# A change to a kernel

A Trainium2 kernel in Tile for eight cores. Each change is traced through the code before it is run; then its result is given, and at the end why.

## The inputs

From the reference program:

~~~python
D_MODEL = 1024
BATCH = 1
SEQ = 512
DEPTH = 1
GRID_W = 64
CTX_LEN = 256
CONV_W = 1024
CONV_K = 3
N_HEADS = 16
HEAD_DIM = 64
ATTN_W = N_HEADS * HEAD_DIM
WIN_ROWS_MAX = 8
WIN_COLS = 16
ROPE_BASE = 10000.0
EPS = 1e-6
N_BRANCH = 2
IN_SIZES = [CONV_W] * 4 + [ATTN_W] * 4 + [D_MODEL] * N_BRANCH
IN_COLS = sum(IN_SIZES)
K_OFF = 4 * CONV_W + ATTN_W
V_END = 4 * CONV_W + 3 * ATTN_W
kernel_name = "hybrid_gated_conv_neighbourhood_attn_block"
_drawn_inputs = setup_float32
def setup_float32(seed: int = 0) -> dict:
    key = jax.random.key(0)
    ks = jax.random.split(key, 16)
    f32 = jnp.float32
    nrm = lambda k, shape, s: jax.random.normal(k, shape, f32) * s
    return {
        "x": nrm(ks[0], (BATCH, SEQ, D_MODEL), 1.0),
        "c": nrm(ks[1], (BATCH, D_MODEL), 1.0),
        "ctx": nrm(ks[2], (BATCH, CTX_LEN, D_MODEL), 1.0),
        "c_ctx": nrm(ks[3], (D_MODEL,), 1.0),
        "w_mod": nrm(ks[4], (DEPTH, D_MODEL, 3 * D_MODEL), D_MODEL ** -0.5),
        "b_mod": nrm(ks[5], (DEPTH, 3 * D_MODEL), 0.02),
        "pre_g": 1.0 + nrm(ks[6], (DEPTH, D_MODEL), 0.05),
        "post_g": 1.0 + nrm(ks[7], (DEPTH, D_MODEL), 0.05),
        "w_in": nrm(ks[8], (DEPTH, D_MODEL, IN_COLS), D_MODEL ** -0.5),
        "conv_w": nrm(ks[9], (DEPTH, CONV_K, CONV_W), CONV_K ** -0.5),
        "conv_b": nrm(ks[10], (DEPTH, CONV_W), 0.02),
        "rpb": nrm(ks[11], (DEPTH, N_HEADS, 2 * WIN_ROWS_MAX - 1, 2 * WIN_COLS - 1), 0.1),
        "w_out_conv": nrm(ks[12], (DEPTH, CONV_W, D_MODEL), CONV_W ** -0.5),
        "w_out_attn": nrm(ks[13], (DEPTH, ATTN_W, D_MODEL), ATTN_W ** -0.5),
        "w_o": nrm(ks[14], (DEPTH, D_MODEL, D_MODEL), D_MODEL ** -0.5),
    }
def setup_float32(seed=0):
    import zlib
    import numpy as np
    out = dict(_drawn_inputs(seed))
    spreads = {}
    factors = {'conv_b': 8.0, 'rpb': 8.0}
    for name, (base, spread) in spreads.items():
        noise = np.random.default_rng([zlib.crc32(name.encode()), seed]).standard_normal(out[name].shape)
        drawn = base * np.exp(spread * noise) if base else spread * noise
        out[name] = __import__('jax').numpy.asarray(drawn.astype(out[name].dtype))
    for name, factor in factors.items():
        out[name] = (out[name] * factor).astype(out[name].dtype)
    return out
def setup_inputs():
    return {k: jnp.asarray(v).astype(jnp.bfloat16) for k, v in setup_float32(0).items()}
~~~

## The kernel

This version passes the check below.

~~~python
import numpy as np
import concourse.bass as bass
from concourse import mybir
from concourse.libnrt import PhysicalAddress, get_dma_mask_from_physical, logical_to_physical_core_id
from concourse.kernels.custom_comms.operand import DstId, remote_transfer
AL = ("core_a", "core_b", "hbm")
BF = mybir.dt.bfloat16
F32 = mybir.dt.float32
ACTF = mybir.ActivationFunctionType
ALU = mybir.AluOpType
AX = mybir.AxisListType
NEG = -1.0e30
def input_shard_spec():
    return {
        "w_mod": (None, None, AL),
        "b_mod": (None, AL),
        "conv_w": (None, None, AL),
        "conv_b": (None, AL),
        "rpb": (None, AL, None, None),
    }
def _const_tables():
    import ml_dtypes
    ident = np.eye(128, dtype=np.float32)
    rot = np.zeros((128, 128), np.float32)
    for h in range(2):
        for q in range(2):
            o = h * 64 + q * 32
            for i in range(16):
                rot[o + 16 + i, o + i] = -1.0
                rot[o + i, o + 16 + i] = 1.0
    gg, rr, jj = np.meshgrid(np.arange(8), np.arange(8), np.arange(8), indexing="ij")
    t = (rr * 64 + gg * 8 + jj).reshape(-1)
    inv = 10000.0 ** (-np.arange(0, 32, 2, dtype=np.float32) / 32)
    ar = (t // 64).astype(np.float32)[:, None] * inv
    ac = (t % 64).astype(np.float32)[:, None] * inv
    ang = np.concatenate([ar, ar, ac, ac], axis=-1).T
    ang = np.concatenate([ang, ang], axis=0)
    sel = np.zeros((8, 16, 2, 8, 8), np.float32)
    for r in range(8):
        for m in range(16):
            sel[r, 15 - m, m // 8, r, m % 8] = 1.0
    cs = np.concatenate([ident, rot, sel.reshape(128, 128)], axis=1)
    trig = np.concatenate([np.cos(ang), np.sin(ang)], axis=1)
    mask = np.full((2, 8, 8, 3, 32), NEG, np.float32)
    for ty, i in enumerate((0, 1, 3)):
        for m in range(16):
            c = 16 * i + m
            s = min(max(c - 8, 0), 48)
            for x in range(32):
                kc = 16 * i - 8 + x
                if 0 <= kc < 64 and s <= kc < s + 16:
                    mask[m // 8, :, m % 8, ty, x] = 0.0
    mask = mask.reshape(128, 96)
    pair = np.zeros((128, 128), np.float32)
    for i in range(128):
        pair[i, i % 32 :: 32] = 1.0
    b = ml_dtypes.bfloat16
    return cs.astype(b), trig.astype(b), mask.astype(b), pair
def kernel(tc, ins, outs):
    nc = tc.nc
    out = outs[0]
    G = [list(range(8))]
    cs_np, trig_np, mask_np, pair_np = _const_tables()
    cs_d = nc.inline_tensor(cs_np, name="c_cs")
    trig_d = nc.inline_tensor(trig_np, name="c_trig")
    mask_d = nc.inline_tensor(mask_np, name="c_mask")
    pair_d = nc.inline_tensor(pair_np, name="c_pair")
    mm = nc.tensor.matmul
    from contextlib import ExitStack
    with ExitStack() as es:
        P = es.enter_context(tc.sbuf_pool(name="persist", bufs=1))
        W = es.enter_context(tc.sbuf_pool(name="work", bufs=2))
        PS = es.enter_context(tc.psum_pool(name="ps", bufs=2))
        ET = mybir.EngineType
        es.enter_context(tc.manual_schedule(engines={ET.PE, ET.Activation, ET.DVE, ET.Pool, ET.SP}))
        def acc():
            return PS.tile([128, 512], F32, name="acc", tag="acc", bufs=2)
        def sbank(shape=(128, 512), dt=F32):
            return PS.tile(list(shape), dt, name="s", tag="s", bufs=4)
        mod = P.tile([128, 8, 6], F32, name="mod")
        uar = P.tile([128, 8, 64], BF, name="uar")
        gr = P.tile([128, 8, 2, 64], BF, name="gr")
        ubr = P.tile([128, 8, 64], BF, name="ubr")
        fin = P.tile([128, 2, 8, 256], BF, name="fin")
        cc = es.enter_context(tc.collective(replica_groups=G, shared_outs=[mod[:], uar[:], gr[:], ubr[:], fin[:]], sems=6))
        sems = list(cc.sems)
        def exchange(dst, src, **pattern):
            r0 = sems.pop(0)
            inc = cc.remote_dma_broadcast_einops(dst, src, remote_sem=r0, **pattern)
            cc.wait_inc(r0, inc, acquire=[dst])
        SYNC = mybir.DependencyInfo(mybir.DependencyClass.Sync, mybir.DependencyReason.DATA)
        NOSYNC = mybir.DependencyInfo(mybir.DependencyClass.NoSync, mybir.DependencyReason.DATA)
        packa = P.tile([16, 128], BF, name="packa")
        packc = P.tile([4, 128], BF, name="packc")
        pack = P.tile([11, 128], BF, name="pack")
        cs = P.tile([128, 384], BF, name="cs")
        ident, rot, sel = cs[:, 0:128], cs[:, 128:256], cs[:, 256:384]
        xs = P.tile([128, 6, 1024], BF, name="xs")
        xg = ins["x"][0].rearrange("(r t j) c -> t r j c", r=8, t=4)
        cr = ins["ctx"][0].rearrange("(t p) c -> t p c", p=128)
        wm = P.tile([128, 8, 384], BF, name="wm")
        wmr = ins["w_mod"][0].rearrange("(k p) c -> p k c", p=128)
        def load_x(t):
            nc.sync.dma_start(out=xs[:, t, :], in_=xg[t])
        wv = ins["w_in"][0].rearrange("(k p) (j c) -> p k j c", p=128, j=10)
        wt = {}
        late_loads = []
        def load_w(j, ks=(0, 8)):
            if j not in wt:
                wt[j] = P.tile([128, 8, 128], BF, name=f"w{j}")
            return nc.sync.dma_start(out=wt[j][:, ks[0] : ks[1], :], in_=wv[:, ks[0] : ks[1], j, bass.ds(pid * 128, 128)])
        eps = P.tile([128, 1], F32, name="eps")
        nc.vector.memset(eps[:], 1e-6)
        act0 = P.tile([128, 1], F32, name="act0")
        nc.scalar.activation(act0[:], eps[:], ACTF.Tanh)
        nc.scalar.dma_start(out=packa[0:8, :], in_=ins["c"][0, :].rearrange("(k p) -> k p", p=128))
        nc.scalar.dma_start(out=packa[8:16, :], in_=ins["c_ctx"][:].rearrange("(k p) -> k p", p=128))
        nc.scalar.dma_start(out=pack[8:11, :], in_=ins["b_mod"][0, :].rearrange("(k p) -> k p", p=128))
        nc.scalar.dma_start(out=pack[0:8, :], in_=ins["pre_g"][0, :].rearrange("(k p) -> k p", p=128))
        nc.gpsimd.dma_start(out=cs[:], in_=cs_d[:])
        load_x(0)
        load_x(1)
        nc.sync.dma_start(out=wm[:, 0:4, :], in_=wmr[:, 0:4, :])
        nc.sync.dma_start(out=wm[:, 4:8, :], in_=wmr[:, 4:8, :])
        load_x(2)
        load_x(3)
        pid = nc.sync.partition_id()
        load_w(5, (0, 4))
        late_loads.append(load_w(5, (4, 8)))
        load_w(4)
        T = P.tile([16, 30, 32], BF, name="T")
        nc.vector.memset(T[:], 0.0)
        wz = P.tile([128, 512], BF, name="wz")
        nc.vector.memset(wz[:], 0.0)
        r_ = ins["rpb"][0]
        src = bass.AP(tensor=r_.tensor, offset=0, ap=[[1, 8], [31, 30], [1, 24]])
        nc.gpsimd.dma_start(out=T[0:8, :, 8:32], in_=src)
        nc.gpsimd.dma_start(out=T[8:16, :, 0:24], in_=src)
        nc.gpsimd.dma_start(out=packc[0:3, :], in_=ins["conv_w"][0])
        nc.gpsimd.dma_start(out=packc[3:4, :], in_=ins["conv_b"][:])
        mask = P.tile([128, 3, 32], BF, name="mask")
        nc.gpsimd.dma_start(out=mask[:], in_=mask_d[:].rearrange("p (a c) -> p a c", a=3))
        trig = P.tile([128, 2, 512], BF, name="trig")
        cosT, sinT = trig[:, 0, :], trig[:, 1, :]
        nc.sync.dma_start(out=xs[:, 4, :], in_=cr[0])
        load_w(6)
        nc.sync.dma_start(out=xs[:, 5, :], in_=cr[1])
        nc.sync.dma_start(out=trig[:], in_=trig_d[:].rearrange("p (a b) -> p a b", a=2))
        pg = P.tile([128, 256], BF, name="pg")
        pgs = ins["post_g"][0]
        nc.sync.dma_start(out=pg[:], in_=bass.AP(tensor=pgs.tensor, offset=0, ap=[[256, 4], [0, 32], [1, 256]]))
        for j in (7, 1, 2, 3, 0):
            load_w(j)
        wg = P.tile([128, 8, 256], BF, name="wg")
        gv = ins["w_in"][0].rearrange("(k p) c -> p k c", p=128)
        nc.sync.dma_start(out=wg[:], in_=gv[:, :, bass.ds(pid * 256 + 8192, 256)])
        pair = P.tile([128, 128], F32, name="pair")
        nc.sync.dma_start(out=pair[:], in_=pair_d[:])
        wo, big = {}, []
        for nm in ("w_out_conv", "w_out_attn", "w_o"):
            wo[nm] = P.tile([128, 8, 1024], BF, name=nm)
            src = ins[nm][0].rearrange("(k p) c -> p k c", p=128)
            for q in range(4):
                d_ = nc.sync.dma_start(out=wo[nm][:, 2 * q : 2 * q + 2, :], in_=src[:, 2 * q : 2 * q + 2, :])
                if len(big) >= 3:
                    tc.add_manual_dep(d_.ins, big[-3].ins.name, SYNC, reason="keep the queues short for the exchanges")
                big.append(d_)
        xo = P.tile([128, 2, 256], BF, name="xo")
        for ph in range(2):
            nc.sync.dma_start(out=xo[:, ph, :], in_=ins["x"][0, bass.ds(pid * 64 + 32 * ph, 32), :].rearrange("t (q c) -> q t c", q=4))
        mhalf = P.tile([128, 8], F32, name="mhalf")
        nc.vector.memset(mhalf[:], -0.5)
        def after(op, *prev):
            for p_ in prev:
                tc.add_manual_dep(op.ins, p_.ins.name, NOSYNC, reason="order")
        wps = acc()
        def warm(n):
            for _ in range(n):
                mm(wps[:], wz[:, 0:128], wz[:], start=True, stop=True)
        hT = P.tile([128, 8, 768], BF, name="hT")
        junk = P.tile([128, 1024], BF, name="junk")
        junk2 = P.tile([128, 1024], BF, name="junk2")
        def square(dst, t, eng):
            if eng == "a":
                nc.scalar.activation(junk[:], xs[:, t, :], ACTF.Square, scale=1.0 / 32.0, accum_out=dst)
            else:
                nc.vector.scalar_tensor_tensor(junk2[:], xs[:, t, :], 1.0 / 1024.0, xs[:, t, :], op0=ALU.mult, op1=ALU.mult, accum_out=dst)
        def rstd(ssq, n=2, other=None):
            se = W.tile([128, n], F32, name="se", bufs=4)
            if other is None:
                nc.vector.tensor_scalar(se[:], ssq, 1e-6, None, op0=ALU.add)
            else:
                nc.vector.scalar_tensor_tensor(se[:], ssq, 1e-6, other, op0=ALU.add, op1=ALU.add)
            rs = W.tile([128, n], F32, name="rs", bufs=4)
            nc.gpsimd.tensor_tensor(rs[:], se[:], mhalf[:, 0:n], op=ALU.pow)
            return rs
        def normed(t, rs):
            xn = W.tile([128, 1024], BF, name="xn", bufs=4)
            nc.vector.tensor_scalar(xn[:], xs[:, t, :], rs, None, op0=ALU.mult)
            return xn
        warm(7)
        pk_ps = PS.tile([128, 32], BF, name="pk_ps", tag="o", bufs=1)
        nc.tensor.transpose(pk_ps[:, 0:16], packa[:], ident[0:16, 0:16])
        cola = P.tile([128, 16], F32, name="cola")
        nc.vector.tensor_copy(cola[:], pk_ps[:, 0:16])
        nc.gpsimd.memset(fin[:], 0.0)
        ssq0 = W.tile([128, 2], F32, name="ssq", bufs=3)
        ssq1 = W.tile([128, 1], F32, name="ssq1")
        square(ssq0[:, 0:1], 0, "a")
        square(ssq0[:, 1:2], 1, "v")
        tc0 = W.tile([128, 16], F32, name="tc0")
        nc.scalar.activation(tc0[:], cola[:], ACTF.Tanh, scale=0.5)
        square(ssq1[:, 0:1], 2, "a")
        ssq3 = W.tile([128, 2], F32, name="ssq", bufs=3)
        nc.scalar.activation(junk[:, 0:512], xs[:, 3, 0:512], ACTF.Square, scale=1.0 / 32.0, accum_out=ssq3[:, 0:1])
        silu2 = P.tile([128, 16], BF, name="silu2")
        nc.vector.scalar_tensor_tensor(silu2[:], tc0[:], 1.0, cola[:], op0=ALU.add, op1=ALU.mult)
        rs0 = rstd(ssq0[:])
        warm(7)
        pb_ps = PS.tile([128, 16], BF, name="pb_ps", tag="o", bufs=1)
        nc.tensor.transpose(pb_ps[:, 0:11], pack[:], ident[0:11, 0:11])
        cols = P.tile([128, 11], F32, name="cols")
        nc.vector.tensor_copy(cols[:], pb_ps[:, 0:11])
        xt_ps = [sbank((128, 2, 512), BF) for i in range(4)]
        def x_tr(t, xn):
            for k in range(8):
                dst = xt_ps[k // 2][:, k % 2, 128 * t : 128 * t + 128].rearrange("p (g r j) -> p r g j", g=2, r=8)
                nc.tensor.transpose(dst, xn[:, 128 * k : 128 * k + 128], ident)
        xn0, xn1 = normed(0, rs0[:, 0:1]), normed(1, rs0[:, 1:2])
        rs2 = rstd(ssq1[:], 1)
        sl = silu2[:].rearrange("p (t k) -> p k t", t=2)
        mod_ps = PS.tile([128, 3, 2], F32, name="mod_ps", tag="o", bufs=1)
        for j in range(3):
            for k in range(8):
                mod_mm = mm(mod_ps[:, j, :], wm[:, k, 128 * j : 128 * j + 128], sl[:, k, :], start=(k == 0), stop=(k == 7))
        x_tr(0, xn0)
        x_tr(1, xn1)
        modl = P.tile([128, 3, 2], F32, name="modl")
        dm = nc.vector.scalar_tensor_tensor(modl[:], mod_ps[:], 0.5, cols[:, 8:11].unsqueeze(2).to_broadcast([128, 3, 2]), op0=ALU.mult, op1=ALU.add)
        nc.vector.scalar_tensor_tensor(junk2[:, 0:512], xs[:, 3, 512:1024], 1.0 / 1024.0, xs[:, 3, 512:1024], op0=ALU.mult, op1=ALU.mult, accum_out=ssq3[:, 1:2])
        for d in late_loads:
            tc.add_manual_dep(d.ins, dm.ins.name, SYNC, reason="keep the queues short for the exchange")
        exchange(mod[:], modl[:].rearrange("p a b -> p (a b)"), repeat="R p f -> S p R f")
        modv = mod[:].rearrange("p r (j t) -> p (r j) t", t=2)
        rs3 = rstd(ssq3[:, 0:1], 1, ssq3[:, 1:2])
        xn2 = normed(2, rs2[:])
        xn3 = normed(3, rs3[:])
        warm(2)
        x_tr(2, xn2)
        x_tr(3, xn3)
        Tb = P.tile([128, 2, 8, 32], BF, name="Tb")
        Tv = T[:].rearrange("p (h d) x -> p h d x", h=2)
        for r in range(8):
            nc.gpsimd.dma_start(out=Tb[16 * r : 16 * r + 16], in_=Tv[:, :, 7 - r : 15 - r, :])
        sfac = P.tile([128, 2, 8], F32, name="sfac")
        for t in range(2):
            nc.vector.scalar_tensor_tensor(sfac[:, t, :], modv[:, 8:16, t], 1.0, cols[:, 0:8], op0=ALU.add, op1=ALU.mult)
        def modulate(a, b, t, srcs, plan):
            for k, e in plan:
                if e == "a":
                    nc.scalar.activation(hT[:, k, a:b], srcs[k], ACTF.Identity, scale=sfac[:, t, k : k + 1], bias=modv[:, k, t : t + 1])
                else:
                    nc.vector.tensor_scalar(hT[:, k, a:b], srcs[k], sfac[:, t, k : k + 1], modv[:, k, t : t + 1], op0=ALU.mult, op1=ALU.add)
        K_ORDER = (0, 2, 1, 4, 3, 5, 6, 7)
        modulate(0, 512, 0, [xt_ps[k // 2][:, k % 2, :] for k in range(8)], [(k, "a" if k in (2, 3, 6) else "v") for k in K_ORDER])
        gtb = P.tile([128, 8], BF, name="gtb")
        nc.vector.tensor_copy(gtb[:], modv[:, 16:24, 0])
        pc_ps = PS.tile([128, 8], BF, name="pc_ps", tag="o", bufs=1)
        nc.tensor.transpose(pc_ps[:, 0:4], packc[:], ident[0:4, 0:4])
        cwh = P.tile([128, 4], F32, name="cwh")
        nc.vector.tensor_scalar(cwh[:], pc_ps[:, 0:4], 0.5, None, op0=ALU.mult)
        def proj(j, a=None, ks=range(8)):
            a = a or acc()
            for k in ks:
                mm(a[:], wt[j][:, k, :], hT[:, k, 0:512], start=(k == 0), stop=(k == 7))
            return a
        kT = P.tile([128, 512], BF, name="kT")
        qT = P.tile([128, 512], BF, name="qT")
        ka, qa = acc(), acc()
        LAG = 4
        for n in range(8 + LAG):
            for a, j, m in ((ka, 5, n), (qa, 4, n - LAG)):
                if 0 <= m < 8:
                    mm(a[:], wt[j][:, K_ORDER[m], :], hT[:, K_ORDER[m], 0:512], start=(m == 0), stop=(m == 7))
        ssqc = W.tile([128, 2], F32, name="ssq", bufs=3)
        square(ssqc[:, 0:1], 4, "a")
        ct_ps = [sbank((128, 4, 256), BF) for i in range(2)]
        def ctx_tr(t, xn):
            for k in range(8):
                nc.tensor.transpose(ct_ps[k // 4][:, k % 4, 128 * (t - 4) : 128 * (t - 4) + 128], xn[:, 128 * k : 128 * k + 128], ident)
        lins = [W.tile([128, 512], BF, name="lin") for _ in range(2)]
        nc.scalar.mul(lins[0][:], ka[:], 1.0)
        square(ssqc[:, 1:2], 5, "a")
        rsc = rstd(ssqc[:])
        xn4, xn5 = normed(4, rsc[:, 0:1]), normed(5, rsc[:, 1:2])
        nc.scalar.mul(lins[1][:], qa[:], 0.125)
        def rot_mm(lin):
            rp = sbank()
            mm(rp[:], rot, lin[:], start=True, stop=True)
            return rp
        def rope(dst, lin, rp):
            t1 = W.tile([128, 512], BF, name="t1")
            nc.vector.tensor_mul(t1[:], lin[:], cosT)
            t2 = W.tile([128, 512], BF, name="t2")
            nc.vector.tensor_mul(t2[:], rp[:], sinT)
            nc.vector.tensor_add(dst[:], t1[:], t2[:])
        vv = P.tile([128, 6, 128], BF, name="vv")
        va = sbank()
        def v_blk(blk):
            for k in range(8):
                mm(va[:, 128 * blk : 128 * blk + 128], hT[:, k, 128 * blk - 64 : 128 * blk + 64], wt[6][:, k, :], start=(k == 0), stop=(k == 7))
        v_blk(1)
        v_blk(2)
        rpk = rot_mm(lins[0])
        rope(kT, lins[0], rpk)
        v_blk(3)
        rpq = rot_mm(lins[1])
        rope(qT, lins[1], rpq)
        for k in range(8):
            for e, g in ((0, 7), (64, 0)):
                mm(va[e : e + 64, 0:128], hT[:, k, 64 * g : 64 * g + 64], wt[6][:, k, :], start=(k == 0), stop=(k == 7))
        nc.scalar.mul(vv[:, 0:4, :].rearrange("p b c -> p (b c)"), va[:], 0.5)
        szb = P.tile([128, 512], BF, name="szb")
        zb = proj(7)
        tz = W.tile([128, 512], BF, name="tz")
        nc.scalar.activation(tz[:], zb[:], ACTF.Tanh, scale=0.5)
        ctx_tr(4, xn4)
        ctx_tr(5, xn5)
        modulate(512, 768, 1, [ct_ps[k // 4][:, k % 4, :] for k in range(8)], [(k, "a" if k in (4, 5, 6) else "v") for k in (0, 4, 1, 2, 5, 3, 6, 7)])
        cg = proj(1)
        bp = PS.tile([128, 2, 8, 32], F32, name="bp", tag="tp", bufs=1)
        for h in range(2):
            mm(bp[:, h], sel, Tb[:, h], start=True, stop=True)
        brs = []
        for h in range(2):
            braw = W.tile([128, 4, 8, 8], BF, name="braw")
            nc.scalar.copy(braw[:], bp[:, h].rearrange("p r (g j) -> p g r j", g=4))
            brs.append(braw)
        bias = P.tile([128, 2, 3, 4, 64], BF, name="bias")
        for ty in range(3):
            for h in range(2):
                mk = mask[:, ty, :].rearrange("p (g o j) -> p g o j", g=4, o=1).to_broadcast([128, 4, 8, 8])
                nc.gpsimd.tensor_tensor(bias[:, h, ty].rearrange("p g (r j) -> p g r j", r=8), brs[h][:], mk, op=ALU.add)
        nc.vector.scalar_tensor_tensor(szb[:], tz[:], 1.0, zb[:], op0=ALU.add, op1=ALU.mult)
        cgs = W.tile([128, 512], BF, name="cgs")
        nc.scalar.copy(cgs[:], cg[:])
        ca = acc()
        for n, k in enumerate((0, 4, 1, 2, 5, 3, 6, 7)):
            mm(ca[:, 0:256], wt[5][:, k, :], hT[:, k, 512:768], start=(n == 0), stop=(n == 7))
        gm = sbank((128, 256))
        for b in range(2):
            for q in range(4):
                mm(gm[32 * q : 32 * q + 32, 128 * b : 128 * b + 128], gtb[:, 2 * q + b : 2 * q + b + 1].to_broadcast([128, 32]), ident, start=True, stop=True)
        kcT = P.tile([128, 256], BF, name="kcT")
        for blk in range(2):
            for k in range(8):
                mm(ca[:, 256 + 128 * blk : 384 + 128 * blk], hT[:, k, 512 + 128 * blk : 640 + 128 * blk], wt[6][:, k, :], start=(k == 0), stop=(k == 7))
        gp = P.tile([128, 256], BF, name="gp")
        nc.vector.tensor_mul(gp[:], gm[:], pg[:])
        nc.scalar.copy(kcT[:], ca[:, 0:256])
        nc.scalar.mul(vv[:, 4:6, :].rearrange("p b c -> p (b c)"), ca[:, 256:512], 0.5)
        ub = P.tile([128, 8, 64], BF, name="ub")
        ubv = ub[:].rearrange("p r (g j) -> p r g j", g=8)
        gv3 = lambda a: a.rearrange("p (g r j) -> p g r j", g=8, r=8)
        nat = lambda a: a.rearrange("p (r g j) -> p g r j", g=8, r=8)
        edge_p = {}
        for i in (0, 3):
            for h in range(2):
                e = P.tile([128, 512], BF, name=f"ep{i}{h}")
                nc.gpsimd.memset(e[:, 0:64] if i == 0 else e[:, 448:512], 0.0)
                edge_p[i, h] = e
        hs = [slice(64 * h, 64 * h + 64) for h in range(2)]
        class Tile_:
            def __init__(s, i):
                s.i = i
                s.g0, s.g1 = max(2 * i - 1, 0), min(2 * i + 3, 8)
                s.nw = 64 * (s.g1 - s.g0)
                s.ty = (0, 1, 1, 2)[i]
                s.wlo = {0: 64, 3: 256}.get(i, 0)
                s.clo = 0 if i == 3 else 256
                s.lo, s.hi = min(s.wlo, s.clo), max(s.wlo + s.nw, s.clo + 256)
                s.vblk = [(0, 1, 4, 5), (1, 2, 4, 5), (2, 3, 4, 5), (4, 5, 3, 0)][i]
                s.q = slice(128 * i, 128 * i + 128)
            def scores(s):
                gk = 1 if s.i == 0 else 0
                s.S = [sbank() for _ in range(2)]
                w = slice(s.wlo, s.wlo + s.nw)
                for h in range(2):
                    mm(s.S[h][:, w], ident, bias[:, h, s.ty].rearrange("p a b -> p (a b)")[:, 64 * gk : 64 * gk + s.nw], start=True, stop=False)
                for h in range(2):
                    mm(s.S[h][:, w], qT[hs[h], s.q], kT[hs[h], 64 * s.g0 : 64 * s.g1], start=False, stop=True)
                for h in range(2):
                    mm(s.S[h][:, s.clo : s.clo + 256], qT[hs[h], s.q], kcT[hs[h], :], start=True, stop=True)
                s.p, s.sm = [], []
                for h in range(2):
                    nmx = W.tile([128, 1], F32, name="nmx", bufs=4)
                    nc.vector.tensor_reduce(nmx[:], s.S[h][:, s.lo : s.hi], axis=AX.X, op=ALU.max, negate=True)
                    p = W.tile([128, 512], BF, name="p", bufs=4)
                    sm = W.tile([128, 1], F32, name="sm", bufs=4)
                    nc.scalar.activation(p[:, s.lo : s.hi], s.S[h][:, s.lo : s.hi], ACTF.Exp, bias=nmx[:], accum_out=sm[:])
                    s.p.append(p)
                    s.sm.append(sm)
            def normalise(s):
                s.pn = []
                for h in range(2):
                    rc = W.tile([128, 1], F32, name="rc", bufs=4)
                    nc.vector.reciprocal(rc[:], s.sm[h][:])
                    pn = edge_p.get((s.i, h)) or W.tile([128, 512], BF, name="pn", bufs=4)
                    nc.vector.tensor_scalar(pn[:, s.lo : s.hi], s.p[h][:, s.lo : s.hi], rc[:], None, op0=ALU.mult)
                    s.pn.append(pn)
            def flip(s):
                s.tp = PS.tile([128, 2, 4, 128], BF, name="tp", tag="tp", bufs=1)
                s.pt = W.tile([128, 2, 4, 128], BF, name="pt", bufs=2)
                for h in range(2):
                    for b in range(4):
                        nc.tensor.transpose(s.tp[:, h, b, :], s.pn[h][:, 128 * b : 128 * b + 128], ident)
                nc.vector.tensor_copy(s.pt[:, 0], s.tp[:, 0])
                nc.scalar.copy(s.pt[:, 1], s.tp[:, 1])
            def values(s):
                o = PS.tile([128, 128], F32, name="o", tag="o", bufs=1)
                for b, vb in enumerate(s.vblk):
                    for h in range(2):
                        mm(o[hs[h], :], vv[:, vb, hs[h]], s.pt[:, h, b, :], start=(b == 0), stop=(b == 3))
                g = 2 * s.i
                nc.vector.tensor_mul(ubv[:, :, g : g + 2].rearrange("p r g j -> p g r j"), o[:].rearrange("p (g r j) -> p g r j", g=2, r=8), szb[:, s.q].rearrange("p (g r j) -> p g r j", g=2, r=8))
        u = P.tile([128, 514], BF, name="u")
        nc.gpsimd.memset(u[:, 0:1], 0.0)
        nc.gpsimd.memset(u[:, 513:514], 0.0)
        gs = P.tile([128, 8, 2, 64], BF, name="gs")
        def gate_piece(t):
            ga = acc()
            for k in range(8):
                mm(ga[:], wg[:, k, 128 * t : 128 * t + 128], hT[:, k, 0:512], start=(k == 0), stop=(k == 7))
            gt_ = W.tile([128, 512], F32, name="gt_")
            nc.scalar.activation(gt_[:], ga[:], ACTF.Tanh, scale=0.5)
            return gt_
        def gate_affine(t, gt_):
            nc.gpsimd.tensor_scalar(gs[:, :, t, :].rearrange("p s (g j) -> p g s j", g=8), gv3(gt_[:]), 0.5, 0.5, op0=ALU.mult, op1=ALU.add)
        def a2a(dst, src):
            exchange(dst, src, rearrange="R p S f -> S p R f")
        q_ = [Tile_(i) for i in range(4)]
        q_[0].scores()
        xi = proj(2)
        q_[0].normalise()
        q_[1].scores()
        za = proj(3)
        nc.vector.tensor_mul(nat(u[:, 1:513]), gv3(xi[:]), gv3(cgs[:]))
        q_[1].normalise()
        q_[0].flip()
        cv0 = W.tile([128, 512], F32, name="cv0", bufs=1)
        nc.gpsimd.tensor_scalar(cv0[:], u[:, 0:512], cwh[:, 0:1], cwh[:, 3:4], op0=ALU.mult, op1=ALU.add)
        cv1 = W.tile([128, 512], F32, name="cv1", bufs=1)
        nc.gpsimd.tensor_scalar(cv1[:], u[:, 1:513], cwh[:, 1:2], None, op0=ALU.mult)
        c01 = W.tile([128, 512], F32, name="c01", bufs=1)
        nc.gpsimd.tensor_tensor(c01[:], cv0[:], cv1[:], op=ALU.add)
        cv2 = W.tile([128, 512], F32, name="cv2", bufs=1)
        nc.gpsimd.tensor_scalar(cv2[:], u[:, 2:514], cwh[:, 2:3], None, op0=ALU.mult)
        cv = W.tile([128, 512], F32, name="cv", bufs=1)
        nc.gpsimd.tensor_tensor(cv[:], c01[:], cv2[:], op=ALU.add)
        q_[2].scores()
        bg = proj(0, ks=range(4))
        q_[1].flip()
        ta = W.tile([128, 512], BF, name="ta")
        nc.scalar.activation(ta[:], za[:], ACTF.Tanh, scale=0.5)
        q_[0].values()
        q_[2].normalise()
        sza = W.tile([128, 512], BF, name="sza")
        nc.vector.scalar_tensor_tensor(sza[:], ta[:], 1.0, za[:], op0=ALU.add, op1=ALU.mult)
        q_[3].scores()
        proj(0, bg, range(4, 8))
        q_[1].values()
        q_[2].flip()
        q_[3].normalise()
        bz = W.tile([128, 512], BF, name="bz")
        nc.vector.tensor_mul(nat(bz[:]), gv3(bg[:]), gv3(sza[:]))
        ua = P.tile([128, 512], BF, name="ua")
        nc.vector.tensor_mul(ua[:], cv[:], bz[:])
        a2a(uar[:], ua[:].rearrange("p (s f) -> p s f", s=8))
        gate_affine(0, gate_piece(0))
        q_[2].values()
        q_[3].flip()
        gt1 = gate_piece(1)
        q_[3].values()
        a2a(ubr[:], ub[:])
        gate_affine(1, gt1)
        a2a(gr[:].rearrange("p a b c -> p a (b c)"), gs[:].rearrange("p a b c -> p a (b c)"))
        ya = acc()
        for ob in range(8):
            for cb in range(8):
                mm(ya[:, 64 * ob : 64 * ob + 64], wo["w_out_conv"][:, cb, 128 * ob : 128 * ob + 128], uar[:, cb, :], start=(cb == 0), stop=(cb == 7))
        m1 = P.tile([128, 8, 64], BF, name="m1")
        nc.vector.tensor_mul(m1[:], ya[:].rearrange("p (a b) -> p a b", a=8), gr[:, 0:4].rearrange("p a b c -> p (a b) c"))
        mg = P.tile([128, 8, 64], BF, name="mg")
        yo = [None, None]
        ov = out[0].rearrange("(a h p) (q c) -> h q p a c", h=2, p=32, q=4)
        def y_b(lo, hi):
            n = hi - lo
            yb = acc()[:, 0 : 64 * n].rearrange("p (a b) -> p a b", a=n)
            for ob in range(lo, hi):
                for cb in range(8):
                    mm(yb[:, ob - lo, :], wo["w_out_attn"][:, cb, 128 * ob : 128 * ob + 128], ubr[:, cb, :], start=(cb == 0), stop=(cb == 7))
            m2 = W.tile([128, 4, 64], BF, name="m2")
            nc.vector.tensor_mul(m2[:, 0:n], yb, gr[:, 4:8].rearrange("p a b c -> p (a b) c")[:, lo:hi])
            nc.vector.tensor_add(mg[:, lo:hi], m1[:, lo:hi], m2[:, 0:n])
        def w_o(ph, ks):
            if ks[0] == 0:
                yo[ph] = sbank((128, 256))
            for k in ks:
                for q in range(4):
                    mm(yo[ph][32 * q : 32 * q + 32, :], mg[:, k, 32 * ph : 32 * ph + 32], wo["w_o"][:, k, 256 * q : 256 * q + 256], start=(k == 0), stop=(k == 7))
        yg, ssy, rsy = {}, {}, {}
        def gated(ph):
            ssy[ph] = W.tile([128, 1], F32, name="ssqy")
            nc.scalar.activation(junk[:, 0:256], yo[ph][:], ACTF.Square, scale=1.0 / 32.0, accum_out=ssy[ph][:])
            yg[ph] = W.tile([128, 256], F32, name="yg")
            nc.vector.tensor_mul(yg[ph][:], yo[ph][:], gp[:])
        def row_rstd(ph):
            sp = PS.tile([128, 1], F32, name="sp", tag="o", bufs=1)
            mm(sp[:], pair[:], ssy[ph][:], start=True, stop=True)
            rt = W.tile([128, 1], F32, name="rt")
            nc.scalar.activation(rt[:], sp[:], ACTF.Sqrt, bias=eps[:])
            rsy[ph] = W.tile([128, 1], F32, name="rsy")
            nc.vector.reciprocal(rsy[ph][:], rt[:])
        def finish(ph):
            ot = P.tile([128, 256], BF, name=f"ot{ph}")
            nc.vector.scalar_tensor_tensor(ot[:], yg[ph][:], rsy[ph][:], xo[:, ph, :], op0=ALU.mult, op1=ALU.add)
            return ot
        def to_rank0(ph, ot):
            for arm in tc.SwitchCoreId([ET.Pool], n=512):
                node, me, rank = arm.node_id_4, int(arm) % 128, arm.logical % 8
                phys = [logical_to_physical_core_id(arm.logical - rank + r, node, trn_type="TRN2") for r in range(8)]
                pa = PhysicalAddress.from_phys(phys[0], node_id=node)
                masks = [get_dma_mask_from_physical(p_, phys[0]) for p_ in phys]
                cc.remote_dma_fused(
                    [
                        remote_transfer(
                            dst_ids=[DstId(rid=pa.rid, pnc=pa.pnc)],
                            dma_engine_mask=masks[rank],
                            remote_sem=sems[ph].sem,
                            src=ot[:],
                            dst=fin[:, ph, rank],
                        )
                    ]
                )
                if rank == 0:
                    cc.wait_inc(sems[ph], sum(bin(m).count("1") for m in masks), acquire=[fin[:, ph]])
            for q in range(4):
                nc.sync.dma_start(out=ov[ph, q], in_=fin[32 * q : 32 * q + 32, ph])
        rt0 = W.tile([128, 1], F32, name="rt")
        nc.scalar.activation(rt0[:], eps[:], ACTF.Sqrt)
        y_b(0, 4)
        y_b(4, 7)
        y_b(7, 8)
        w_o(0, range(8))
        gated(0)
        w_o(1, range(0, 6))
        row_rstd(0)
        to_rank0(0, finish(0))
        w_o(1, range(6, 8))
        gated(1)
        row_rstd(1)
        to_rank0(1, finish(1))
~~~

## The check

Each version is built for the chip and then run in the instruction-level simulator with its race detector on. The run must end, and the outputs must be finite and agree with the reference within bounds. A version can fail by a data race, a semaphore race, a deadlock, NaN or inf, wrong values, a read of memory that it has not written, or a refusal by the build. The simulator fills memory that was never written with NaN and refuses most reads of bytes that still belong to an earlier tile. Tile gives a tile its slot at its first write; tiles of one tag take their slots in the order in which the code first writes them, while other ready work may be reordered; a deadlock over slots is found when the kernel is built.

## Change 1, to the kernel above

~~~diff
--- before.py
+++ after.py
@@ -198,16 +198,15 @@
             xn = W.tile([128, 1024], BF, name="xn", bufs=4)
             nc.vector.tensor_scalar(xn[:], xs[:, t, :], rs, None, op0=ALU.mult)
             return xn
+        ssq0 = W.tile([128, 2], F32, name="ssq", bufs=3)
+        square(ssq0[:, 1:2], 1, "v")
         warm(7)
         pk_ps = PS.tile([128, 32], BF, name="pk_ps", tag="o", bufs=1)
         nc.tensor.transpose(pk_ps[:, 0:16], packa[:], ident[0:16, 0:16])
         cola = P.tile([128, 16], F32, name="cola")
         nc.vector.tensor_copy(cola[:], pk_ps[:, 0:16])
-        nc.gpsimd.memset(fin[:], 0.0)
-        ssq0 = W.tile([128, 2], F32, name="ssq", bufs=3)
         ssq1 = W.tile([128, 1], F32, name="ssq1")
         square(ssq0[:, 0:1], 0, "a")
-        square(ssq0[:, 1:2], 1, "v")
         tc0 = W.tile([128, 16], F32, name="tc0")
         nc.scalar.activation(tc0[:], cola[:], ACTF.Tanh, scale=0.5)
         square(ssq1[:, 0:1], 2, "a")
@@ -269,6 +268,8 @@
         nc.tensor.transpose(pc_ps[:, 0:4], packc[:], ident[0:4, 0:4])
         cwh = P.tile([128, 4], F32, name="cwh")
         nc.vector.tensor_scalar(cwh[:], pc_ps[:, 0:4], 0.5, None, op0=ALU.mult)
+        for ph in range(2):
+            nc.vector.memset(fin[:, ph], 0.0)
         def proj(j, a=None, ks=range(8)):
             a = a or acc()
             for k in ks:
~~~

### Trace

1. The hunks, in order.
 - `ssq0` and `square(ssq0[:, 1:2], 1, "v")` move above `warm(7)`. Touched: tag "ssq" (bufs=3), `junk2`, `xs[:, 1]`, and the Vector order around the `cola` copy.
 - `nc.gpsimd.memset(fin[:], 0.0)` is removed from the Pool queue.
 - Two `nc.vector.memset(fin[:, ph], 0.0)` appear after `cwh`, hence after the first exchange. `fin` is [128, 2, 8, 256] bf16, and each memset covers 2048 elements per partition.
 - No PSUM bank, collective semaphore or allocation size changes.

2. Names and slots for the moved square. `square`, `junk2` and `xs` are all defined above the new position. The "ssq" tag is still first written in the order `ssq0`, `ssq3`, `ssqc`: three tiles for three slots, so no slot is reused. Column 1 of `ssq0` comes from Vector and column 0 from `square(ssq0[:, 0:1], 0, "a")`. Both precede `rstd(ssq0[:])`, so each byte has its writer before the read. The ScalarE square uses `junk`, so the scratch tiles do not collide.

3. Can the earlier square deadlock? Vector now waits for `xs[:, 1]` before copying `cola`, which leads through `silu2`, `mod_mm` and `modl` to `dm`. One SP load waits on `dm`: the `late_loads` entry, `load_w(5, (4, 8))`. SP issues `load_x(0)` and `load_x(1)` first, and neither waits on Vector. `pk_ps` also needs only `packa`, `cs` and the earlier warm matmuls. No cycle forms.

4. Is the new memset legal? `fin` is in SBUF, its dtype is bf16, and `fin[:, ph]` runs contiguously over [8, 256] on 128 partitions. The halves are ph=0 (bytes 0 to 4095 of each partition's row) and ph=1 (4096 to 8191), which together cover the tile. VectorE may write SBUF. There is no input tensor, so the two-input quadrant rule does not arise. The neighbours are the `cwh` scalar op before and the rope multiplies after, and none touches `fin`.

5. Can a peer's write reach rank 0's `fin` before rank 0's memset, or land while it runs? This is the main suspicion: `fin` is in `shared_outs`, and the first exchange no longer follows the clear. That exchange writes only `mod`. Remote writes to `fin` come only from `to_rank0`, with `dst=fin[:, ph, rank]`, so a peer's chain must be followed backwards.
 - The send reads `ot`. `finish` builds it from `yg` and `rsy`, which come from `yo`, then `mg`, then `m1`, then `ya`.
 - `ya` reads `uar[:, cb, :]`, and `a2a(uar[:], ...)` ends in `cc.wait_inc(r0, inc, acquire=[dst])`. The pattern `R p S f -> S p R f` takes a part from every source rank, rank 0 included.

6. What orders rank 0's own part after its memsets? The exchange sends `ua`, written by `nc.vector.tensor_mul(ua[:], cv[:], bz[:])`, well after the memsets in the code. Vector is under `manual_schedule`, so its written order stands. The Trainium skill states in its PSUM page that the VectorE queue is strict FIFO and that engine-attached semaphore updates fire on completion. The send waits for the tick of `ua`, a Vector tick after both memsets. The chain on every peer is therefore: rank 0 memsets, `ua`, send, peer's wait on `uar`, `ya`, `ot`, write to `fin`. It holds for ph=0 and for ph=1, since both memsets stand before `ua`. The suspicion closes on the `acquire=[dst]` wait for `uar`.

7. Rank 0's own write, and the output reads. Rank 0's write into `fin` is issued from Pool, where the memset formerly stood; the memset is now on another engine. Its source `ot` is a Vector result later than both memsets, so waiting for `ot` covers them. The output DMAs, `in_=fin[32 * q : 32 * q + 32, ph]`, run on SP after the switch. On rank 0 the `wait_inc` acquires `fin[:, ph]`. On ranks 1 to 7 no remote data arrives, and the DMA reads the zeros, a tracked dependence on the Vector write. No NaN bytes are read.

8. Does removing the Pool memset take a wait away? Its only consumers were accesses to `fin`, covered above. The next Pool op, `rstd`'s pow, reads `se` and `mhalf`, both Vector results with their own waits. The collective's entry code, with any ready signal, is not printed; the printed chain of steps 5 and 6 does not need it.

9. Weighing: no fault was found on any schedule. The riskiest new access is rank 0's late clear of `fin` against the peers' final writes. It is closed by the `uar` exchange, whose rank 0 part follows the clear. Extra Vector time changes only speed. A refusal by the builder over a local write to a shared output between exchanges remains a small unknown. The forecast is a pass.

Verdict before the run: it passes the check (chance of passing: 88 in 100).

### Result

The version passed the check.

## Why change 1 passed

A near version read memory that it had not written, or went out of bounds:

~~~text
concourse.bass_interp.WorkerFailure: Worker process crashed during simulation: 2 (exit code 1), 3 (exit code 1), 4 (exit code 1), 5 (exit code 1), 6 (exit code 1), 7 (exit code 1), 8 (exit code 1)
Worker 2 raised RuntimeError: Attempt to read data for sbuf tensor fin_109 (id: 10) accessed memory that's uninitialized
(The other workers' errors are in this exception's `raised`, and on stderr.)
~~~

From that version to this one:

~~~diff
--- before.py
+++ after.py
@@ -199,4 +199,6 @@
             nc.vector.tensor_scalar(xn[:], xs[:, t, :], rs, None, op0=ALU.mult)
             return xn
+        ssq0 = W.tile([128, 2], F32, name="ssq", bufs=3)
+        square(ssq0[:, 1:2], 1, "v")
         warm(7)
         pk_ps = PS.tile([128, 32], BF, name="pk_ps", tag="o", bufs=1)
@@ -204,8 +206,6 @@
         cola = P.tile([128, 16], F32, name="cola")
         nc.vector.tensor_copy(cola[:], pk_ps[:, 0:16])
-        ssq0 = W.tile([128, 2], F32, name="ssq", bufs=3)
         ssq1 = W.tile([128, 1], F32, name="ssq1")
         square(ssq0[:, 0:1], 0, "a")
-        square(ssq0[:, 1:2], 1, "v")
         tc0 = W.tile([128, 16], F32, name="tc0")
         nc.scalar.activation(tc0[:], cola[:], ACTF.Tanh, scale=0.5)
@@ -269,4 +269,6 @@
         cwh = P.tile([128, 4], F32, name="cwh")
         nc.vector.tensor_scalar(cwh[:], pc_ps[:, 0:4], 0.5, None, op0=ALU.mult)
+        for ph in range(2):
+            nc.vector.memset(fin[:, ph], 0.0)
         def proj(j, a=None, ks=range(8)):
             a = a or acc()
~~~

The change is safe because `fin` is still cleared, only later and on another engine. The near version drops the clear. There workers 2 to 8 crashed, and worker 2 stopped on a read of uninitialized `fin_109`; the other workers' errors are not printed. The message does not name the reading instruction, but the only printed line that reads `fin` is `nc.sync.dma_start(out=ov[ph, q], in_=fin[32 * q : 32 * q + 32, ph])`. That line follows the arms and runs on every core, while the sends target `phys[0]` only, so seven cores have no other writer of `fin`. The two added `nc.vector.memset(fin[:, ph], 0.0)` lines give all of those bytes a local writer.

The easiest place to break was rank 0, where a late clear could meet a peer's push. `ua` is written on Vector after both memsets, and VectorE is strict FIFO (skill page). Each peer's `ya` reads `uar`, an acquired buffer, so it waits for the full count, rank 0's push included. A peer's `ot`, and so its push into `fin`, comes after that. The rule is from the code and the settled facts: `cc.wait_inc` holds later accesses to its `acquire=` buffers, and a rearrange push adds from every sender.

On a chip. No chip run of this version is shown, and a pass in the simulator leaves that open.

The trace in hindsight. The forecast was right. Steps 5 to 7 decided it: the `uar` exchange orders the clear before the peers' pushes, and the Vector memset supplies the bytes that the other ranks read out.
Step 4 is false in naming the rope multiplies as the Vector neighbours after the memsets: the `tensor_scalar` of `rsc = rstd(ssqc[:])` and the two `normed` calls for `xn4` and `xn5` come first. None of them touches `fin`, so the finding stands. Recounted: 2048 elements and 4096 bytes per half, and three "ssq" tiles for three slots, all hold.
The result settles the doubt of step 9 about a builder refusal, and that of step 8 about the unprinted collective entry, for this program.

To carry over. When the clear of a buffer that peers push into is moved later, check that it still precedes some data every peer must acquire before pushing, and that cores receiving no push still have a writer before they read the buffer.
